# A change to a kernel

A Trainium2 kernel in Tile for eight cores. Each change is traced through the code before it is run; then its result is given, and at the end why.

## The inputs

From the reference program:

~~~python
D_MODEL = 1024
BATCH = 1
SEQ = 512
DEPTH = 2
HEAD_DIM = 64
A_GROUPS = ((128, 1), (512, 4), (2048, 16))
A_HEADS_PER_GROUP = 4
A_HEADS = A_HEADS_PER_GROUP * len(A_GROUPS)
A_WIDTH = A_HEADS * HEAD_DIM
B_HEADS = D_MODEL // HEAD_DIM
B_WIDTH = B_HEADS * HEAD_DIM
N_A = DEPTH // 2
N_B = DEPTH - N_A
D_FF = 2816
CONV_W = 3
ROPE_DIM = HEAD_DIM // 4
ROPE_THETA = 500000.0
BLK = 128
EPS = 1e-6
NEG = -1e30
kernel_name = "yoco_dilated_fox_convffn_trunk"
_drawn_inputs = setup_float32
def setup_float32(seed: int = 0) -> dict:
    key = jax.random.key(0)
    ks = jax.random.split(key, 14)
    def nrm(k, shape, fan_in):
        return jax.random.normal(k, shape, jnp.float32) * fan_in ** -0.5
    return {
        "x": jax.random.normal(ks[0], (BATCH, SEQ, D_MODEL), jnp.float32),
        "norm_gains": 1.0 + 0.05 * jax.random.normal(ks[1], (DEPTH, 4, D_MODEL), jnp.float32),
        "w_qkv_a": nrm(ks[2], (N_A, D_MODEL, 3 * A_WIDTH), D_MODEL),
        "w_o_a": nrm(ks[3], (N_A, A_WIDTH, D_MODEL), A_WIDTH),
        "w_q_b": nrm(ks[4], (N_B, D_MODEL, B_WIDTH), D_MODEL),
        "w_o_b": nrm(ks[5], (N_B, B_WIDTH, D_MODEL), B_WIDTH),
        "kv_norm": 1.0 + 0.05 * jax.random.normal(ks[6], (D_MODEL,), jnp.float32),
        "w_kvf": nrm(ks[7], (D_MODEL, 2 * B_WIDTH + B_HEADS), D_MODEL),
        "b_f": 3.0 + 0.5 * jax.random.normal(ks[8], (B_HEADS,), jnp.float32),
        "w_up": nrm(ks[9], (DEPTH, D_MODEL, 2 * D_FF), D_MODEL),
        "conv_w": nrm(ks[10], (DEPTH, CONV_W, 2 * D_FF), CONV_W),
        "conv_b": 0.01 * jax.random.normal(ks[11], (DEPTH, 2 * D_FF), jnp.float32),
        "w_down": nrm(ks[12], (DEPTH, D_FF, D_MODEL), D_FF),
    }
def setup_float32(seed=0):
    import zlib
    import numpy as np
    out = dict(_drawn_inputs(seed))
    spreads = {}
    factors = {'conv_b': 4.734}
    for name, (base, spread) in spreads.items():
        noise = np.random.default_rng([zlib.crc32(name.encode()), seed]).standard_normal(out[name].shape)
        drawn = base * np.exp(spread * noise) if base else spread * noise
        out[name] = __import__('jax').numpy.asarray(drawn.astype(out[name].dtype))
    for name, factor in factors.items():
        out[name] = (out[name] * factor).astype(out[name].dtype)
    return out
def setup_inputs():
    return {k: jnp.asarray(v).astype(jnp.bfloat16) for k, v in setup_float32(0).items()}
~~~

## The kernel

This version passes the check below. Parts that the changes do not touch are left out, as marked.

~~~python
import numpy as np
import ml_dtypes
from concourse import bass, mybir
from concourse.replica_groups import PhysicalAddress, get_dma_mask_from_physical, logical_to_physical_core_id
BF = mybir.dt.bfloat16
F32 = mybir.dt.float32
ACT = mybir.ActivationFunctionType
ALU = mybir.AluOpType
AX = mybir.AxisListType
ET = mybir.EngineType
P = 128
T = 512
H = 256
D = 1024
KC = 8
OT = 32
FF = 352
EPS = 1e-6
NEG = -1e30
GROUPS = [list(range(8))]
SUBS = ((0, 128), (128, 128), (256, 96))
def input_shard_spec():
    return {}
def _tables():
# ... lines 25 to 28 left out
    def m(q, k, g):
        d = q[:, None] - k[None, :]
        ok = (d >= 0) & (d <= 128) if g == 0 else (d >= 0) & (d % (4 if g == 1 else 16) == 0)
        return np.where(ok, 0.0, NEG)
    for par in range(2):
# ... lines 34 to 56 left out
def kernel(tc, ins, outs):
# ... lines 58 to 68 left out
    with ExitStack() as st:
        wp = st.enter_context(tc.sbuf_pool(name="wp", bufs=1))
        ps = st.enter_context(tc.psum_pool(name="ps", bufs=1))
        def psM(name, dtype=F32):
            return ps.tile([P, 512 if dtype == F32 else 1024], dtype, tag="psM", name=name, bufs=5)
        def psN(name, dtype=F32):
            return ps.tile([P, 512 if dtype == F32 else 1024], dtype, tag="psN", name=name, bufs=3)
        def after(ins, fn):
            with tc.issue_after(ins.ins):
                return fn()
        EXPSET, GELUSET = "natural_log_exp_and_others", "gelu_apprx_tanh_and_others"
        nc.scalar.preload_act_table_set(EXPSET)
        def warm(dst, n, w=512):
            for _ in range(n):
                nc.tensor.matmul(dst[:, 0:w], ident, ones[:, 0:w], start=True, stop=True, skip_group_check=True)
        def sb(shape, dtype, name):
            return wp.tile(shape, dtype, name=name)
# ... lines 86 to 96 left out
        xt_in = [wp.tile([P, D], BF, tag=f"xt{i}", name=f"x{i}") for i in range(4)]
        wqkv = wp.tile([P, KC, 9, 64], BF, tag="wqkv", name="wqkv")
        wq_src = ins["w_qkv_a"][0].rearrange("(c p) (q j f) -> p c q j f", p=P, q=9, j=4)
        def load_x(hf):
            for o in range(2):
                pp = par if o == 0 else 1 - par
                nc.sync.dma_start(out=xt_in[2 * hf + o][:], in_=xv[P * hf:P * hf + P, bass.ds(pp, 1), :].rearrange("u o d -> u (o d)"))
        load_x(0)
# ... lines 105 to 113 left out
        for hf in range(2):
            nc.sync.dma_start(out=xown[hf * OT:(hf + 1) * OT], in_=x[bass.ds(pid * OT + hf * H, OT), :])
        nc.sync.dma_start(out=maskB[:].rearrange("p a b -> p (a b)"), in_=masks_d[bass.ds(par, 1), :, 512:1536].rearrange("o p f -> p (o f)"))
        woAB = wp.tile([P, 8, D], BF, tag="big", bufs=2, name="woAB")
# ... lines 118 to 125 left out
        nc.sync.dma_start(out=cw_in[12:16], in_=ins["conv_b"].rearrange("l (h f) -> (l h) f", h=2)[:, bass.ds(pid * FF, FF)])
        dep_on = [None]
        def late_dma(**kw):
            d = nc.sync.dma_start(**kw)
            if dep_on[0] is not None:
                tc.add_manual_dep(d.ins, dep_on[0].ins.name, mybir.DependencyInfo(mybir.DependencyClass.Sync, mybir.DependencyReason.DATA), reason="defer")
            return d
        wup = [sb([P, KC, 2, FF], BF, f"wup{l}") for l in range(2)]
        wdn = [sb([P, 3, D], BF, f"wdn{l}") for l in range(2)]
        def load_up(l):
            src = ins["w_up"][l].rearrange("(c p) (g f) -> p c g f", p=P, g=2)
            for k in range(0, KC, 4):
                for g in range(2):
                    late_dma(out=wup[l][:, k:k + 4, g], in_=src[:, k:k + 4, g, bass.ds(pid * FF, FF)])
        def load_down(l):
            for s, (o, n) in enumerate(SUBS):
                late_dma(out=wdn[l][0:n, s], in_=ins["w_down"][l][bass.ds(pid * FF + o, n), :])
        wk = sb([P, KC, P], BF, "wk")
# ... lines 144 to 148 left out
        wob = wp.tile([P, 8, D], BF, tag="big", bufs=2, name="wob")
        def load_layer1():
            late_dma(out=sel[:], in_=sel_d[bass.ds(pid, 1)].rearrange("o p f -> p (o f)"))
            kvf = ins["w_kvf"].rearrange("(c p) f -> p c f", p=P)
            late_dma(out=wf[:], in_=kvf[:, :, 2 * D:2 * D + 16])
            late_dma(out=wk[:], in_=kvf[:, :, bass.ds(pid * P, P)])
            late_dma(out=wq[:], in_=ins["w_q_b"][0].rearrange("(c p) f -> p c f", p=P)[:, :, bass.ds(pid * P, P)])
            late_dma(out=wv[:], in_=kvf[:, :, bass.ds(pid * P + D, P)])
            late_dma(out=bf_in[:], in_=ins["b_f"].rearrange("(p o) -> p o", o=1))
        def load_wob():
            late_dma(out=wob[:], in_=ins["w_o_b"][0].rearrange("(c p) f -> p c f", p=P))
# ... lines 160 to 164 left out
        def gain_row(l, n):
            i = (l * 4 + n) * 8
            return gt[:, i:i + 8]
        sqj = sb([P, D], BF, "sqj")
        xT = [wp.tile([P, KC, P], BF, tag=f"xT{i}", name=f"xT{i}") for i in range(4)]
# ... lines 170 to 175 left out
        QKT = [sb([P, 2, P], BF, f"QKT{hf}") for hf in range(2)]
        QKT2 = [sb([P, 2, P], BF, f"QKT2{hf}") for hf in range(2)]
        KO = [sb([64, P], BF, f"KO{hf}") for hf in range(2)]
        SA = [sb([P, 8, 2, 16], BF, f"SA{hf}") for hf in range(2)]
        RA = [sb([P, 8, 2, 16], BF, f"RA{hf}") for hf in range(2)]
        PT0 = [wp.tile([P, 4 + 4 * hf, P], BF, tag="PT", bufs=2, name=f"PT0{hf}") for hf in range(2)]
        h = [sb([P, KC, OT], F32, f"h{hf}") for hf in range(2)]
        for hf in range(2):
            nc.gpsimd.memset(SA[hf][64:128], 0.0)
        def x_transpose(i):
            pt = psN(f"pt{i}", BF)
            for k in range(KC):
                nc.tensor.transpose(pt[:, k * P:(k + 1) * P], xt_in[i][:, k * P:(k + 1) * P], ident)
            nc.vector.tensor_copy(xT[i][:].rearrange("p k t -> p (k t)"), pt[:])
        def x_square(hf, o):
            nc.scalar.activation(sqj[:], xt_in[2 * hf + o][:], ACT.Square, accum_out=ssq0[hf][:, o:o + 1])
        def x_rstd(hf):
            nc.scalar.activation(rstd0[hf][:], ssq0[hf][:], ACT.Ln, bias=epst[:], scale=1.0 / D)
            nc.scalar.activation(rstd0[hf][:], rstd0[hf][:], ACT.Exp, scale=-0.5)
        def fold_qkv(k):
            nc.vector.tensor_scalar(wqkv[:, k], wqkv[:, k], gt[:, k:k + 1], None, ALU.mult)
        pqk, pqv, pqo = {}, {}, {}
        def mm_qk(hf, k):
            nc.tensor.matmul(pqk[hf][:, 0:384], xT[2 * hf][:, k, :], wqkv[:, k, 0:6, :], start=(k == 0), stop=(k == KC - 1))
        def mm_v(hf, k):
            nc.tensor.matmul(pqv[hf][:, 0:192], xT[2 * hf][:, k, :], wqkv[:, k, 6:9, :], start=(k == 0), stop=(k == KC - 1))
        def mm_oth(hf, k):
            nc.tensor.matmul(pqo[hf][:, 0:128], xT[2 * hf + 1][:, k, :], wqkv[:, k, 3:7:3, :], start=(k == 0), stop=(k == KC - 1))
        def evac_qk(hf):
            nc.scalar.activation(qk[hf][:].rearrange("p a b -> p (a b)"), pqk[hf][:, 0:384], ACT.Copy, scale=rstd0[hf][:, 0:1])
        def evac_v(hf):
            nc.scalar.activation(v0[hf][:].rearrange("p a b -> p (a b)"), pqv[hf][:, 0:192], ACT.Copy, scale=rstd0[hf][:, 0:1])
        def evac_oth(hf):
            nc.vector.tensor_scalar(ko[hf][:, 0], pqo[hf][:, 0:64], rstd0[hf][:, 1:2], None, ALU.mult)
            nc.vector.tensor_scalar(vo[hf][:], pqo[hf][:, 64:128], rstd0[hf][:, 1:2], None, ALU.mult)
        def rope_apply(eng, r, i, n, name):
            t1 = sb([P, n, 16], F32, f"t1_{name}")
            t2 = sb([P, n, 16], F32, f"t2_{name}")
            def tab(a, b, c):
                return rope[:, i, a, b:c].unsqueeze(1).to_broadcast([P, n, c - b])
            eng.tensor_tensor(t1[:], r, tab(0, 0, 16), ALU.mult)
            eng.tensor_tensor(t2[:, :, 0:8], r[:, :, 8:16], tab(1, 0, 8), ALU.mult)
            eng.tensor_tensor(t2[:, :, 8:16], r[:, :, 0:8], tab(1, 8, 16), ALU.mult)
            eng.tensor_tensor(r, t1[:], t2[:], ALU.add)
        Ss = {}
        def s_masks(hf):
            mk, w = (maskA, 256) if hf == 0 else (maskB, 512)
            Ss[hf] = [psM(f"S{hf}{i}") for i in range(2)]
            mf = mk[:].rearrange("p a b -> p (a b)")
            for i in (1, 0):
                nc.tensor.matmul(Ss[hf][i][:, 0:w], ident, mf[:, i * w:(i + 1) * w], start=True, stop=False)
        def qk_transpose(hf):
            pt = psN(f"ptq{hf}", BF)
            p2 = psN(f"ptk{hf}", BF)
            nc.tensor.transpose(pt[:, 0:128], qk[hf][:, 0:2, :].rearrange("p a b -> p (a b)"), ident)
            nc.tensor.transpose(pt[:, 128:256], qk[hf][:, 3:5, :].rearrange("p a b -> p (a b)"), ident)
            nc.tensor.transpose(p2[64:128, 0:128], qk[hf][:, 2, :], ident)
            nc.tensor.transpose(p2[64:128, 128:256], qk[hf][:, 5, :], ident)
            nc.tensor.transpose(p2[0:64, 256:384], ko[hf][:, 0, :], ident)
            nc.scalar.copy(QKT[hf][:, 0:2].rearrange("p a b -> p (a b)"), pt[:, 0:256])
            nc.vector.tensor_copy(QKT2[hf][64:128].rearrange("p a b -> p (a b)"), p2[64:128, 0:256])
            nc.vector.tensor_copy(KO[hf][:], p2[0:64, 256:384])
        def s_qk(hf):
            S0, S1 = Ss[hf]
            n = hf + 1
            mms = []
            for g, Q in enumerate((QKT, QKT2)):
                for b in range(n):
                    mms.append((S1[:, (g * n + b) * P:(g * n + b + 1) * P], Q[hf][64:128, 0], Q[b][64:128, 1]))
            for i, a in enumerate(mms):
                nc.tensor.matmul(*a, start=False, stop=(i == len(mms) - 1))
            mms = []
            for b in range(n):
                mms.append((S0[:, 2 * b * P:(2 * b + 1) * P], QKT[hf][0:64, 0], QKT[b][0:64, 1]))
                mms.append((S0[:, (2 * b + 1) * P:(2 * b + 2) * P], QKT[hf][0:64, 0], KO[b][:]))
            for i, a in enumerate(mms):
                nc.tensor.matmul(*a, start=False, stop=(i == len(mms) - 1))
        nm0, pe0, L0, dg0 = {}, {}, {}, {}
        def a_max(hf):
            w = 256 * (hf + 1)
            nm = nm0[hf] = wp.tile([P, 4], F32, tag="nm", bufs=4, name=f"nma{hf}")
            nc.vector.reduce_max(nm[:, 0:1], Ss[hf][1][:, 0:w], axis=AX.X)
            nc.vector.reduce_max(nm[:, 1:2], Ss[hf][0][:, 0:w], axis=AX.X)
            nc.vector.tensor_scalar(nm[:, 2:3], nm[:, 0:1], nm[:, 1:2], -0.125, ALU.max, ALU.mult)
        def a_exp(hf, between=None):
            w = 256 * (hf + 1)
            pe = pe0[hf] = wp.tile([P, 1024], BF, tag="pe", bufs=3, name=f"pea{hf}")
            L = L0[hf] = wp.tile([P, 2], F32, tag="L", bufs=4, name=f"La{hf}")
            for i in (1, 0):
                nc.scalar.activation(pe[:, i * w:(i + 1) * w], Ss[hf][i][:, 0:w], ACT.Exp, bias=nm0[hf][:, 2:3], scale=0.125, accum_out=L[:, i:i + 1])
                if i == 1 and between is not None:
                    between()
        def a_diag(hf):
            L = L0[hf]
            nc.vector.tensor_tensor(L[:, 0:1], L[:, 0:1], L[:, 1:2], ALU.add)
            nc.vector.reciprocal(L[:, 0:1], L[:, 0:1])
            dg = dg0[hf] = wp.tile([P, P], BF, tag="dg", bufs=6, name=f"dga{hf}")
            nc.vector.tensor_scalar(dg[:], ident, L[:, 0:1], None, ALU.mult)
        def a_pT(hf):
            n = 2 * (hf + 1)
            for half in range(2):
                pT = psN(f"pTa{hf}{half}")
                for b in range(n):
                    bb = half * n + b
                    nc.tensor.matmul(pT[:, b * P:(b + 1) * P], pe0[hf][:, bb * P:(bb + 1) * P], dg0[hf][:], start=True, stop=True)
                (nc.vector.tensor_copy if half == 0 else nc.scalar.copy)(PT0[hf][:, half * n:(half + 1) * n], pT[:, 0:n * P].rearrange("p (b q) -> p b q", b=n))
        def a_pv(hf):
            O = psN(f"O{hf}")
            n = hf + 1
            for b in range(n):
                nc.tensor.matmul(O[0:64, 0:P], v0[b][:, 0, :], PT0[hf][:, 2 * b, :], start=(b == 0), stop=False, skip_group_check=True)
                nc.tensor.matmul(O[0:64, 0:P], vo[b][:], PT0[hf][:, 2 * b + 1, :], start=False, stop=(b == n - 1), skip_group_check=True)
            for b in range(n):
                nc.tensor.matmul(O[64:128, 0:P], v0[b][:, 1, :], PT0[hf][:, 2 * n + b, :], start=(b == 0), stop=(b == n - 1), skip_group_check=True)
            for b in range(n):
                nc.tensor.matmul(O[0:64, P:2 * P], v0[b][:, 2, :], PT0[hf][:, 3 * n + b, :], start=(b == 0), stop=(b == n - 1), skip_group_check=True)
            nc.vector.tensor_copy(SA[hf][:, :, 0, :], O[:, 0:P].rearrange("p (s u) -> p s u", s=8))
            return nc.vector.tensor_copy(SA[hf][0:64, :, 1, :], O[0:64, P:2 * P].rearrange("p (s u) -> p s u", s=8))
        class Exchange:
            def __init__(self, hf, items, **kw):
                self.dsts = [d for d, _ in items]
                with tc.collective(replica_groups=GROUPS, shared_outs=self.dsts, sems=len(items), stream=f"half{hf}") as cc:
                    self.cc, self.sems = cc, cc.sems
                    self.incs = [cc.remote_dma_broadcast_einops(d, s, remote_sem=cc.sems[n], **kw) for n, (d, s) in enumerate(items)]
            def wait(self):
                for sem, inc, d in zip(self.sems, self.incs, self.dsts):
                    self.cc.wait_inc(sem, inc, acquire=[d])
        A2A = dict(rearrange="R p S f -> S p R f")
        GATHER = dict(repeat="R p f -> S p R f")
        def a_send(hf):
            return Exchange(hf, [(RA[hf][:].rearrange("p r a f -> p r (a f)"), SA[hf][:].rearrange("p s a f -> p s (a f)"))], **A2A)
        def mix0(hf):
            mix = psN(f"mixa{hf}")
            for m in range(KC):
                for jj in range(4):
                    for a, w in ((0, woA), (1, woB)):
                        rhs = RA[hf][:, 2 * jj:2 * jj + 2, a, :].rearrange("p r u -> p u r")
                        mm = nc.tensor.matmul(mix[:, m * OT:(m + 1) * OT], w[:, jj, m * P:(m + 1) * P], rhs, start=(jj == 0 and a == 0), stop=(jj == 3 and a == 1))
            return mix, mm
        def square_of(src, name):
            sq = wp.tile([P, KC, OT], BF, tag="sq", bufs=3, name=f"sq{name}")
            nc.scalar.activation(sq[:], src, ACT.Square)
            return sq
        def rstd_from(sq, name):
            pm = psN(f"pm{name}")
            for k in range(KC):
                nc.tensor.matmul(pm[:, 0:OT], onesD[:], sq[:, k, :], start=(k == 0), stop=(k == KC - 1))
            r = wp.tile([P, OT], F32, tag="rstd", bufs=4, name=f"rs{name}")
            nc.scalar.activation(r[:], pm[:, 0:OT], ACT.Ln, bias=epst[:])
            return r, nc.scalar.activation(r[:], r[:], ACT.Exp, scale=-0.5)
        XT, R2 = {}, {}
        r2_exp = {}
        hb_last = {}
        def bc(row, ks=slice(0, KC)):
            return row[:, ks].unsqueeze(2).to_broadcast([P, ks.stop - ks.start, OT])
        def rb(r, n):
            return r[:].unsqueeze(1).to_broadcast([P, n, OT])
        halves = (slice(0, 4), slice(4, 8))
        def gather(hf, hb, name):
            XT[hf] = [wp.tile([P, 8, 4 * OT], BF, tag=f"XT{hf}{q}", bufs=1, name=f"XT{name}{q}") for q in range(2)]
            return Exchange(hf, [(XT[hf][q][:], hb[:, ks].rearrange("p k t -> p (k t)")) for q, ks in enumerate(halves)], **GATHER)
        class AddGather:
            def __init__(self, src, hf, l, n, name, g2=None):
                self.src = src[:, 0:H].rearrange("p (k t) -> p k t", k=KC)
                self.hf, self.l, self.n, self.name, self.g2 = hf, l, n, name, g2
                self.hb = wp.tile([P, KC, OT], BF, tag="hb", bufs=3, name=f"hb{name}")
                self.mg = wp.tile([P, KC, OT], F32, tag="mg", bufs=2, name=f"mg{name}")
                if g2 is not None:
                    self.g12 = wp.tile([P, KC], F32, tag="g12", bufs=2, name=f"g12{name}")
                    self.base = wp.tile([P, KC, OT], F32, tag="hg", bufs=2, name=f"hg{name}")
                    self.acc = wp.tile([P, KC, OT], F32, tag="mgg", bufs=2, name=f"mgg{name}")
                    nc.gpsimd.tensor_tensor(self.g12[:], gain_row(l, n), gain_row(*g2), ALU.mult)
                    nc.gpsimd.tensor_tensor(self.base[:], h[hf][:], bc(gain_row(*g2)), ALU.mult)
                else:
                    self.base, self.acc, self.g12 = h[hf], self.mg, gain_row(l, n)
            def square(self):
                self.sq = square_of(self.src, self.name)
                nc.vector.tensor_tensor(self.acc[:], self.src, bc(self.g12), ALU.mult)
            def rstd(self):
                self.r, _ = rstd_from(self.sq, self.name)
            def send(self):
                hf, hb, acc = self.hf, self.hb, self.acc
                for q, ks in enumerate(halves):
                    nc.vector.tensor_tensor(acc[:, ks], acc[:, ks], rb(self.r, 4), ALU.mult)
                    hb_last[hf] = nc.vector.tensor_tensor(hb[:, ks], self.base[:, ks], acc[:, ks], ALU.add)
                self.ex = gather(hf, hb, self.name)
            def update(self):
                hf, mg = self.hf, self.mg
                if self.g2 is not None:
                    nc.vector.tensor_tensor(mg[:], self.src, bc(gain_row(self.l, self.n)), ALU.mult)
                    nc.vector.tensor_tensor(mg[:], mg[:], rb(self.r, KC), ALU.mult)
                eng = nc.vector if self.g2 is not None else nc.gpsimd
                eng.tensor_tensor(h[hf][:], h[hf][:], mg[:], ALU.add)
                self.sq2 = square_of((h[hf] if self.g2 is not None else self.hb)[:], self.name + "n")
            def send_r2(self):
                hf = self.hf
                R = R2[hf] = wp.tile([P, 8, OT], F32, tag=f"R2{hf}", bufs=1, name=f"R2{self.name}")
                r2, r2_exp[hf] = rstd_from(self.sq2, self.name + "n")
                self.ex2 = Exchange(hf, [(R[:], r2[:])], **GATHER)
            def all_but_r2(self):
                self.square()
                self.rstd()
                self.send()
                self.update()
        def r2v(hf):
            return R2[hf][:].rearrange("p r t -> p (r t)")
        def xt_k(hf, k):
            return XT[hf][k // 4][:, :, (k % 4) * OT:(k % 4 + 1) * OT]
        cwt = sb([P, 3, 16], F32, "cwt")
        dgc = [sb([P, 2, 3, P], BF, f"dgc{l}") for l in range(2)]
        def conv_consts():
            pcw = psN("pcw", BF)
            for s, (o, n) in enumerate(SUBS):
                nc.tensor.transpose(pcw[0:n, s * 16:(s + 1) * 16], cw_in[:, o:o + n], ident[0:16, 0:16])
            nc.vector.tensor_copy(cwt[:].rearrange("p a b -> p (a b)")[0:96], pcw[0:96, 0:48])
            nc.vector.tensor_copy(cwt[:].rearrange("p a b -> p (a b)")[96:128, 0:32], pcw[96:128, 0:32])
        def conv_diags(l):
            n = SUBS[2][1]
            for hf in range(2):
                for jx in range(3):
                    i = (l * 3 + jx) * 2 + hf
                    nc.vector.tensor_scalar(dgc[l][0:n, hf, jx, 0:n], ident[0:n, 0:n], cwt[0:n, 2, i:i + 1], None, ALU.mult)
        pus, ap_t, gels = {}, {}, {}
        G = {}
        gi = [None]
        def up(l, hf, sx, half, ks=range(KC)):
            o, n = SUBS[sx]
            key = (hf, sx, half)
            if ks[0] == 0:
                pus[key] = psM(f"pu{l}{hf}{sx}{half}")
            for k in ks:
                mm = nc.tensor.matmul(pus[key][0:n, 0:H], wup[l][:, k, half, o:o + n], xt_k(hf, k), start=(k == 0), stop=(k == KC - 1))
            return mm
        tap = {}
        def conv1(l, hf, sx, half):
            o, n = SUBS[sx]
            cw = [cwt[0:n, sx, (l * 3 + jx) * 2 + half:(l * 3 + jx) * 2 + half + 1] for jx in range(3)]
            nm = f"{l}{hf}{sx}{half}"
            if hf == 0:
                ap_t[sx, half] = wp.tile([P, T + 2], BF, tag=f"ap{sx}{half}", name=f"ap{nm}")
                nc.gpsimd.memset(ap_t[sx, half][:, 0:2], 0.0)
            if (sx, half) == (0, 0):
                G[hf] = wp.tile([P, 3, H], BF, tag=f"G{hf}", name=f"G{l}{hf}")
            t0, t1 = hf * H, (hf + 1) * H
            ap = ap_t[sx, half]
            nc.vector.tensor_tensor(ap[0:n, 2 + t0:2 + t1], pus[hf, sx, half][0:n, 0:H], r2v(hf)[0:n], ALU.mult)
            if sx == 2:
                pc = psM(f"pc{nm}")
                for jx in range(3):
                    nc.tensor.matmul(pc[0:n, 0:H], dgc[l][0:n, half, jx, 0:n], ap[0:n, t0 + jx:t1 + jx], start=(jx == 0), stop=(jx == 2))
                tap[hf, sx, half] = pc
            else:
                ts = tap[hf, sx, half] = [wp.tile([P, H], BF, tag=f"cv{i}", bufs=3, name=f"cv{nm}{i}") for i in range(3)]
                for jx in (2, 1, 0):
                    src = ap[0:n, jx + t0:jx + t1]
                    if jx == 0:
                        nc.vector.tensor_scalar(ts[jx][0:n], src, cw[jx], None, ALU.mult)
                    else:
                        nc.scalar.activation(ts[jx][0:n], src, ACT.Copy, scale=cw[jx])
        def conv2(l, hf, sx, half):
            o, n = SUBS[sx]
            cb = cwt[0:n, sx, 12 + l * 2 + half:13 + l * 2 + half]
            t = tap[hf, sx, half]
            if sx < 2:
                a, b, c = t
                nc.vector.tensor_tensor(c[0:n], c[0:n], b[0:n], ALU.add)
                nc.vector.tensor_tensor(c[0:n], c[0:n], a[0:n], ALU.add)
                t = c
            if half == 0:
                gels[hf, sx] = wp.tile([P, H], BF, tag="gel", bufs=4, name=f"gel{l}{hf}{sx}")
                gi[0] = nc.scalar.activation(gels[hf, sx][0:n], t[0:n, 0:H], ACT.Gelu_apprx_tanh, bias=cb)
            else:
                nc.vector.scalar_tensor_tensor(G[hf][0:n, sx], t[0:n, 0:H], cb, gels[hf, sx][0:n], ALU.add, ALU.mult)
        CH = 2
        SR, RR, pds = {}, {}, {}
        def rs_alloc(l, hf):
            SR[hf] = [wp.tile([P, 8, 8 // CH, OT], BF, tag=f"SR{hf}", bufs=CH, name=f"SR{l}{hf}{c}") for c in range(CH)]
            RR[hf] = [wp.tile([P, 8, 8 // CH * OT], BF, tag=f"RR{hf}", bufs=CH, name=f"RR{l}{hf}{c}") for c in range(CH)]
        def down(l, hf, m, sxs=(0, 1, 2), w=2):
            if sxs[0] == 0:
                pds[hf, m] = psM(f"pd{l}{hf}{m}")
            pd = pds[hf, m]
            for i in range(w):
                for sx in sxs:
                    n = SUBS[sx][1]
                    nc.tensor.matmul(pd[:, i * H:(i + 1) * H], wdn[l][0:n, sx, (m + i) * P:(m + i + 1) * P], G[hf][0:n, sx], start=(sx == 0), stop=(sx == 2))
            if sxs[-1] == 2:
                c, mi = divmod(m, 8 // CH)
                dst = SR[hf][c][:, :, mi:mi + w, :]
                src = pd[:, 0:w * H].rearrange("p (m s t) -> p s m t", m=w, s=8)
                if (m // w) % 2 == 0:
                    return nc.vector.tensor_copy(dst, src)
                return nc.scalar.copy(dst, src)
        def rs(hf):
            return Exchange(hf, [(RR[hf][c][:], SR[hf][c][:].rearrange("p s m t -> p s (m t)")) for c in range(len(SR[hf]))], **A2A)
        def rs_sum(l, hf):
            f = psN(f"f{l}{hf}")
            w = 8 // CH * OT
            for c in range(CH):
                for r in range(8):
                    nc.tensor.matmul(f[:, c * w:(c + 1) * w], ident, RR[hf][c][:, r, :], start=(r == 0), stop=(r == 7), skip_group_check=True)
            return f
        def ffn(l, ag, mixb, pre, mid):
            seq = [(hf, sx, half) for hf in range(2) for sx in range(3) for half in range(2)]
            def u(i):
                up(l, *seq[i])
            def c1(i):
                conv1(l, *seq[i])
            def c2(i):
                conv2(l, *seq[i])
            for q in range(2):
                for half in range(2):
                    up(l, 0, 0, half, range(4 * q, 4 * q + 4))
                if q == 0:
                    ag[0].send_r2()
            u(2)
            ag[0].ex2.wait()
            mixb()
            ag[1].square()
            u(3)
            ag[1].rstd()
            c1(0)
            ag[1].send()
            c1(1)
            ag[1].update()
            u(4)
            ag[1].ex.wait()
            c1(2)
            u(5)
            ag[1].send_r2()
            after(r2_exp[1], lambda: nc.scalar.preload_act_table_set(GELUSET))
            pre()
            c2(0)
            c1(3)
            c2(1)
            u(6)
            ag[1].ex2.wait()
            c1(4)
            c2(2)
            u(7)
            c1(5)
            c2(3)
            c2(4)
            u(8)
            c1(6)
            c2(5)
            u(9)
            c1(7)
            c2(6)
            u(10)
            c1(8)
            c2(7)
            rs_alloc(l, 0)
            rs_alloc(l, 1)
            down(l, 0, 0)
            c1(9)
            down(l, 0, 2)
            c2(8)
            c1(10)
            down(l, 0, 4)
            c2(9)
            down(l, 0, 6)
            rsA = rs(0)
            c2(10)
            after(gi[0], lambda: nc.scalar.preload_act_table_set(EXPSET))
            u(11)
            mid("d0")
            rsA.wait()
            down(l, 1, 0, (0, 1), 1)
            down(l, 1, 1, (0, 1), 1)
            c1(11)
            mid("d1")
            c2(11)
            mid("d2")
            down(l, 1, 0, (2,), 1)
            down(l, 1, 1, (2,), 1)
            mid("d3")
            down(l, 1, 2)
            down(l, 1, 4)
            mid("d4")
            down(l, 1, 6)
            return rs(1)
        K1 = sb([P, T], BF, "K1")
        Q1 = sb([P, T], BF, "Q1")
        VT = [sb([P, H], BF, f"VT{hf}") for hf in range(2)]
# ... lines 561 to 564 left out
        SB = [sb([P, 8, OT], BF, f"SB{hf}") for hf in range(2)]
        RB = [sb([P, 8, OT], BF, f"RB{hf}") for hf in range(2)]
        pk, pq1, pv1, pf = {}, {}, {}, {}
        def proj(dst, w, hf, ks, n=P):
            for k in ks:
                mm = nc.tensor.matmul(dst[0:n, 0:H], w[:, k, :], xt_k(hf, k), start=(k == 0), stop=(k == KC - 1))
            return mm
        def qkv1(hf, send):
            pf[hf], pk[hf], pq1[hf], pv1[hf] = (psM(f"{n}{hf}") for n in ("pf", "pk", "pq1", "pv1"))
            for q in range(2):
                ks = range(4 * q, 4 * q + 4)
                proj(pf[hf], wf, hf, ks, 16)
                mm = proj(pk[hf], wk, hf, ks)
                if q == 0:
                    send()
                proj(pq1[hf], wq, hf, ks)
            proj(pv1[hf], wv, hf, range(KC))
            return mm
        def forget(hf):
            ts = slice(hf * H, (hf + 1) * H)
            nc.vector.tensor_tensor(fz[hf][:], pf[hf][0:16, 0:H], r2v(hf)[0:16], ALU.mult)
            nc.scalar.activation(fa[hf][:], fz[hf][:], ACT.Abs, bias=bfc[:])
            nc.scalar.activation(fa[hf][:], fa[hf][:], ACT.Exp, scale=-1.0)
            nc.scalar.activation(fa[hf][:], fa[hf][:], ACT.Ln, bias=1.0)
            nc.vector.tensor_tensor(K1[:, ts], pk[hf][:, 0:H], r2v(hf), ALU.mult)
            nc.vector.tensor_scalar(fm[hf][:], fz[hf][:], bfc[:], 0.0, ALU.add, ALU.min)
            nc.vector.tensor_tensor(Q1[:, ts], pq1[hf][:, 0:H], r2v(hf), ALU.mult)
            init = 0.0 if hf == 0 else fc[0][:, H - 1:H]
            nc.vector.tensor_tensor_scan(fc[hf][:], fm[hf][:], fa[hf][:], init, ALU.add, ALU.subtract)
            nc.vector.tensor_copy(crow[0:16, ts], fc[hf][:])
            nc.vector.tensor_tensor(crow[32:48, ts], fc[hf][:], crow[0:16, ts], ALU.subtract)
            nc.vector.tensor_tensor(VT[hf][:], pv1[hf][:, 0:H], r2v(hf), ALU.mult)
        def v_transpose(hf):
            pvt = psN(f"pvt{hf}", BF)
            for i in range(2):
                nc.tensor.transpose(pvt[:, i * P:(i + 1) * P], VT[hf][:, i * P:(i + 1) * P], ident)
            nc.scalar.copy(V1[:, 2 * hf:2 * hf + 2].rearrange("p i d -> p (i d)"), pvt[:, 0:H])
        Sx, nmx, pex, Lx, dgx, PTx, o1 = {}, {}, {}, {}, {}, {}, {}
        def sA(i):
            W = (i + 1) * P
            if i == 0:
                Sx[0] = [S[:, 256:384] for S in Sx[1]]
            else:
                Sx[i] = [psM(f"S1{i}{hd}") for hd in range(2)]
            for hd in range(2):
# ... lines 610 to 615 left out
        def sS(i):
            W = (i + 1) * P
            for hd in range(2):
                nc.tensor.matmul(Sx[i][hd][:, 0:W], sel[:, hd * P:(hd + 1) * P], crow[:, 0:W], start=False, stop=(i != 1))
        def sB(i):
            W = (i + 1) * P
            nm = wp.tile([P, 4], F32, tag="nm", bufs=4, name=f"nmb{i}")
            for hd in range(2):
                nc.vector.reduce_max(nm[:, hd:hd + 1], Sx[i][hd][:, 0:W], axis=AX.X)
            nc.vector.tensor_scalar(nm[:, 0:2], nm[:, 0:2], -0.125, None, ALU.mult)
            nmx[i] = nm
        def sX(i):
            W = (i + 1) * P
            nm = nmx[i]
            pe = wp.tile([P, 2, 512], BF, tag="pe", bufs=3, name=f"peb{i}")
            L = wp.tile([P, 2], F32, tag="L", bufs=4, name=f"Lb{i}")
            for hd in range(2):
                nc.scalar.activation(pe[:, hd, 0:W], Sx[i][hd][:, 0:W], ACT.Exp, bias=nm[:, hd:hd + 1], scale=0.125, accum_out=L[:, hd:hd + 1])
            pex[i], Lx[i] = pe, L
        def sC(i):
            nc.vector.reciprocal(Lx[i][:], Lx[i][:])
            dgx[i] = []
            for hd in range(2):
                dg = wp.tile([P, P], BF, tag="dg", bufs=6, name=f"dgb{i}{hd}")
                nc.vector.tensor_scalar(dg[:], ident, Lx[i][:, hd:hd + 1], None, ALU.mult)
                dgx[i].append(dg)
        def sD(tiles):
            blocks = [(i, b) for i in tiles for b in range(i + 1)]
            PT = wp.tile([P, 2, 4, P], BF, tag="PT", bufs=2, name=f"PT{tiles[0]}")
            for i in tiles:
                PTx[i] = PT[:, :, 2:3] if i == 0 else PT
            for hd in range(2):
                pT = psM(f"pTc{tiles[0]}{hd}")
                for n, (i, b) in enumerate(blocks):
                    nc.tensor.matmul(pT[:, n * P:(n + 1) * P], pex[i][:, hd, b * P:(b + 1) * P], dgx[i][hd][:], start=True, stop=True)
                nb = len(blocks)
                (nc.vector.tensor_copy if hd == 0 else nc.scalar.copy)(PT[:, hd, 0:nb], pT[:, 0:nb * P].rearrange("p (b q) -> p b q", b=nb))
        def sE(tiles):
            hf = tiles[0] // 2
            if hf not in o1:
                o1[hf] = psN(f"o1{hf}")
            for i in tiles:
                c = (i % 2) * P
                for hd in range(2):
                    for b in range(i + 1):
                        nc.tensor.matmul(o1[hf][hd * 64:(hd + 1) * 64, c:c + P], V1[:, b, hd * 64:(hd + 1) * 64], PTx[i][:, hd, b, :],
                                         start=(b == 0), stop=(b == i), skip_group_check=True)
            c0, n = min(tiles) % 2, len(tiles)
            return nc.vector.tensor_copy(SB[hf][:, 4 * c0:4 * c0 + 4 * n, :], o1[hf][:, c0 * P:(c0 + n) * P].rearrange("p (s t) -> p s t", t=OT))
        def mix1(hf):
            mix = psN(f"mixb{hf}")
            for m in range(KC):
                for r in range(8):
                    mm = nc.tensor.matmul(mix[:, m * OT:(m + 1) * OT], wob[:, r, m * P:(m + 1) * P], RB[hf][:, r, :], start=(r == 0), stop=(r == 7))
            return mix
        def b_send(hf):
            return Exchange(hf, [(RB[hf][:], SB[hf][:])], **A2A)
        with tc.manual_schedule(engines={ET.PE, ET.DVE, ET.Activation}):
            pg = psN("pg", BF)
            nc.tensor.transpose(pg[:, 0:72], gains_in[:], ident[0:72, 0:72])
            nc.vector.tensor_copy(gt[:], pg[:, 0:72])
            x_transpose(0)
            x_transpose(1)
            for k in range(KC):
                fold_qkv(k)
            x_square(0, 0)
            x_square(0, 1)
            x_rstd(0)
            for hf in range(2):
                pqk[hf], pqv[hf], pqo[hf] = psM(f"pqk{hf}"), psM(f"pqv{hf}"), psM(f"pqo{hf}")
                if hf == 0:
                    for k in range(KC):
                        mm_oth(0, k)
                        mm_qk(0, k)
# ... lines 690 to 696 left out
            x_transpose(2)
            qk_transpose(0)
            x_square(1, 0)
            s_qk(0)
# ... lines 701 to 703 left out
            for k in range(KC):
                mm_qk(1, k)
            px = psN("px", BF)
            for k in range(KC):
                nc.tensor.transpose(px[:, k * 64:(k + 1) * 64], xown[:, k * P:(k + 1) * P], ident[0:64, 0:64])
            pxv = px[:, 0:512].rearrange("p (k f t) -> p k f t", k=8, f=2)
            for hf in range(2):
                nc.vector.tensor_copy(h[hf][:], pxv[:, :, hf])
            x_square(1, 1)
            x_rstd(1)
            a_diag(0)
            for k in range(KC):
                mm_oth(1, k)
            a_pT(0)
            evac_qk(1)
            for k in range(KC):
                mm_v(1, k)
            a_last = a_pv(0)
            xa = a_send(0)
            evac_oth(1)
            rope_apply(nc.gpsimd, ko[1][:, :, 0:16], 3, 1, "o1")
            rope_apply(nc.vector, qk[1][:, :, 0:16], 2, 6, "q1")
            evac_v(1)
            s_masks(1)
            qk_transpose(1)
            s_qk(1)
            xa.wait()
            conv_consts()
            a_max(1)
            mix, _ = mix0(0)
            ag = {0: AddGather(mix, 0, 0, 1, "m0a", (0, 2))}
            a_exp(1, ag[0].square)
            ag[0].rstd()
            a_diag(1)
            ag[0].send()
            a_pT(1)
            ag[0].update()
            a_pv(1)
            xa = a_send(1)
            ag[0].ex.wait()
            dep_on[0] = a_last
            load_up(0)
            conv_diags(0)
            def mixb0():
                xa.wait()
                mix, _ = mix0(1)
                ag[1] = AddGather(mix, 1, 0, 1, "m0b", (0, 2))
            def pre0():
                dep_on[0] = hb_last[1]
                load_down(0)
                load_layer1()
                load_wob()
            def fold1(ws):
                for w in ws:
                    for k in range(KC):
                        g = gain_row(1, 0) if w is wq else gt[:, 64:72]
                        nc.vector.tensor_scalar(w[:, k], w[:, k], g[:, k:k + 1], None, ALU.mult)
            def ffn_sum(l, hf, n, name):
                f = rs_sum(l, hf)
                ag[hf] = AddGather(f, hf, l, n, name)
                ag[hf].square()
            def mid0(at):
                if at == "d2":
                    ffn_sum(0, 0, 3, "e0a")
                elif at == "d3":
                    ag[0].rstd()
                    ag[0].send()
                elif at == "d4":
                    ag[0].update()
                    fold1([wf, wk])
            rsB = ffn(0, ag, mixb0, pre0, mid0)
# ... lines 775 to 796 left out
            ag[1].ex.wait()
            dep_on[0] = qkv1(1, ag[1].send_r2)
            load_up(1)
            load_down(1)
# ... lines 801 to 815 left out
            xb.wait()
            mix = mix1(0)
            ag[0] = AddGather(mix, 0, 1, 1, "m1a", (1, 2))
            ag[0].square()
            sX(2)
# ... lines 821 to 831 left out
            oall = {1: wp.tile([OT, 2, 8, 512], BF, tag="big", bufs=2, name="oall1")}
            for r in range(8):
                nc.vector.memset(oall[1][:, :, r], 0.0)
            def mixb1():
                xb.wait()
                mix = mix1(1)
                ag[1] = AddGather(mix, 1, 1, 1, "m1b", (1, 2))
            orow = {0: wp.tile([OT, D], BF, tag="xt0", name="orowA")}
            tail = wp.tile([OT, 2, D], F32, tag="wqkv", name="tail")
            htok, fg = tail[:, 0], tail[:, 1]
            grow = wp.tile([OT, D], BF, tag="xt2", name="grow")
            fin = {}
            def pre1():
                nc.scalar.dma_start(out=grow[:], in_=ins["norm_gains"][1, 3:4, :].to_broadcast([OT, D]))
            def mid1(at):
                if at == "d0":
                    hb2 = wp.tile([P, KC, OT], BF, tag="hb", bufs=3, name="hb2")
                    nc.gpsimd.tensor_copy(hb2[:], h[1][:])
                    ph = psN("ph", BF)
                    for k in range(KC):
                        nc.tensor.transpose(ph[0:OT, k * P:(k + 1) * P], hb2[:, k, :], ident)
                    nc.scalar.copy(htok, ph[0:OT, :])
                elif at == "d2":
# ... lines 855 to 857 left out
                    fin["mg"] = wp.tile([P, KC, OT], F32, tag="mg", bufs=2, name="mgfa")
                    nc.vector.tensor_tensor(fin["mg"][:], fin["src"], bc(gain_row(1, 3)), ALU.mult)
                elif at == "d3":
                    r, _ = rstd_from(fin["sq"], "fa")
                    mg = fin["mg"]
                    hb = fin["hb"] = wp.tile([P, KC, OT], BF, tag="hb", bufs=3, name="hbfa")
                    nc.vector.tensor_tensor(mg[:], mg[:], rb(r, KC), ALU.mult)
                    nc.vector.tensor_tensor(hb[:], h[0][:], mg[:], ALU.add)
                elif at == "d4":
                    po = psN("po", BF)
                    for k in range(KC):
                        nc.tensor.transpose(po[0:OT, k * P:(k + 1) * P], fin["hb"][:, k, :], ident)
# ... lines 870 to 886 left out
        oall[0] = wp.tile([OT, 8, D], BF, tag="big", bufs=2, name="oall0")
# ... lines 888 to 910 left out
        orow[1] = wp.tile([OT, 2, 512], BF, tag="xt3", name="orowB")
        for q in range(2):
            cs = slice(q * 512, (q + 1) * 512)
            nc.vector.scalar_tensor_tensor(orow[1][:, q], fg[:, cs], rf[:], htok[:, cs], ALU.mult, ALU.add)
        to_root([orow[1][:, q] for q in range(2)], [oall[1][:, q] for q in range(2)])
        for q in range(2):
            nc.sync.dma_start(out=out[0, H:T].rearrange("(r p) d -> p r d", r=8)[:, :, q * 512:(q + 1) * 512], in_=oall[1][:, q])
~~~

## The check

Each version is built for the chip and then run in the instruction-level simulator with its race detector on. The run must end, and the outputs must be finite and agree with the reference within bounds. A version can fail by a data race, a semaphore race, a deadlock, NaN or inf, wrong values, a read of memory that it has not written, or a refusal by the build. The simulator fills memory that was never written with NaN and refuses most reads of bytes that still belong to an earlier tile. Tile gives a tile its slot at its first write; tiles of one tag take their slots in the order in which the code first writes them, while other ready work may be reordered; a deadlock over slots is found when the kernel is built.

## Change 1, to the kernel above

~~~diff
--- before.py
+++ after.py
@@ -224,8 +224,9 @@
             mf = mk[:].rearrange("p a b -> p (a b)")
             for i in (1, 0):
                 nc.tensor.matmul(Ss[hf][i][:, 0:w], ident, mf[:, i * w:(i + 1) * w], start=True, stop=False)
-        def qk_transpose(hf):
+        def qk_transpose(hf, wn=0):
             pt = psN(f"ptq{hf}", BF)
+            warm(psN(f"scr{hf}"), wn)
             p2 = psN(f"ptk{hf}", BF)
             nc.tensor.transpose(pt[:, 0:128], qk[hf][:, 0:2, :].rearrange("p a b -> p (a b)"), ident)
             nc.tensor.transpose(pt[:, 128:256], qk[hf][:, 3:5, :].rearrange("p a b -> p (a b)"), ident)
@@ -271,10 +272,12 @@
             nc.vector.reciprocal(L[:, 0:1], L[:, 0:1])
             dg = dg0[hf] = wp.tile([P, P], BF, tag="dg", bufs=6, name=f"dga{hf}")
             nc.vector.tensor_scalar(dg[:], ident, L[:, 0:1], None, ALU.mult)
-        def a_pT(hf):
+        def a_pT(hf, wn=0):
             n = 2 * (hf + 1)
             for half in range(2):
                 pT = psN(f"pTa{hf}{half}")
+                if half == 0:
+                    warm(pT, wn)
                 for b in range(n):
                     bb = half * n + b
                     nc.tensor.matmul(pT[:, b * P:(b + 1) * P], pe0[hf][:, bb * P:(bb + 1) * P], dg0[hf][:], start=True, stop=True)
@@ -304,8 +307,9 @@
         GATHER = dict(repeat="R p f -> S p R f")
         def a_send(hf):
             return Exchange(hf, [(RA[hf][:].rearrange("p r a f -> p r (a f)"), SA[hf][:].rearrange("p s a f -> p s (a f)"))], **A2A)
-        def mix0(hf):
+        def mix0(hf, wn=0):
             mix = psN(f"mixa{hf}")
+            warm(mix, wn)
             for m in range(KC):
                 for jj in range(4):
                     for a, w in ((0, woA), (1, woB)):
@@ -398,11 +402,12 @@
         pus, ap_t, gels = {}, {}, {}
         G = {}
         gi = [None]
-        def up(l, hf, sx, half, ks=range(KC)):
+        def up(l, hf, sx, half, ks=range(KC), wn=0):
             o, n = SUBS[sx]
             key = (hf, sx, half)
             if ks[0] == 0:
                 pus[key] = psM(f"pu{l}{hf}{sx}{half}")
+                warm(pus[key], wn)
             for k in ks:
                 mm = nc.tensor.matmul(pus[key][0:n, 0:H], wup[l][:, k, half, o:o + n], xt_k(hf, k), start=(k == 0), stop=(k == KC - 1))
             return mm
@@ -425,22 +430,24 @@
                     nc.tensor.matmul(pc[0:n, 0:H], dgc[l][0:n, half, jx, 0:n], ap[0:n, t0 + jx:t1 + jx], start=(jx == 0), stop=(jx == 2))
                 tap[hf, sx, half] = pc
             else:
-                ts = tap[hf, sx, half] = [wp.tile([P, H], BF, tag=f"cv{i}", bufs=3, name=f"cv{nm}{i}") for i in range(3)]
+                ts = tap[hf, sx, half] = [wp.tile([P, H], BF, tag=f"cv{i}", bufs=5 if i == 2 else 3, name=f"cv{nm}{i}") for i in range(3)]
                 for jx in (2, 1, 0):
                     src = ap[0:n, jx + t0:jx + t1]
                     if jx == 0:
                         nc.vector.tensor_scalar(ts[jx][0:n], src, cw[jx], None, ALU.mult)
                     else:
                         nc.scalar.activation(ts[jx][0:n], src, ACT.Copy, scale=cw[jx])
+        def conv_add(hf, sx, half):
+            n = SUBS[sx][1]
+            if sx < 2:
+                a, b, c = tap[hf, sx, half]
+                nc.vector.tensor_tensor(c[0:n], c[0:n], b[0:n], ALU.add)
+                nc.vector.tensor_tensor(c[0:n], c[0:n], a[0:n], ALU.add)
+                tap[hf, sx, half] = c
         def conv2(l, hf, sx, half):
             o, n = SUBS[sx]
             cb = cwt[0:n, sx, 12 + l * 2 + half:13 + l * 2 + half]
             t = tap[hf, sx, half]
-            if sx < 2:
-                a, b, c = t
-                nc.vector.tensor_tensor(c[0:n], c[0:n], b[0:n], ALU.add)
-                nc.vector.tensor_tensor(c[0:n], c[0:n], a[0:n], ALU.add)
-                t = c
             if half == 0:
                 gels[hf, sx] = wp.tile([P, H], BF, tag="gel", bufs=4, name=f"gel{l}{hf}{sx}")
                 gi[0] = nc.scalar.activation(gels[hf, sx][0:n], t[0:n, 0:H], ACT.Gelu_apprx_tanh, bias=cb)
@@ -485,28 +492,34 @@
                 conv2(l, *seq[i])
             for q in range(2):
                 for half in range(2):
-                    up(l, 0, 0, half, range(4 * q, 4 * q + 4))
+                    up(l, 0, 0, half, range(4 * q, 4 * q + 4), 8 if q == half == 0 else 0)
                 if q == 0:
                     ag[0].send_r2()
+            def ca(i):
+                conv_add(*seq[i])
             u(2)
             ag[0].ex2.wait()
+            c1(0)
+            c1(1)
             mixb()
             ag[1].square()
+            ca(0)
             u(3)
             ag[1].rstd()
-            c1(0)
+            ca(1)
             ag[1].send()
-            c1(1)
+            c1(2)
+            u(4)
             ag[1].update()
-            u(4)
             ag[1].ex.wait()
-            c1(2)
+            ca(2)
+            c1(3)
             u(5)
             ag[1].send_r2()
             after(r2_exp[1], lambda: nc.scalar.preload_act_table_set(GELUSET))
             pre()
             c2(0)
-            c1(3)
+            ca(3)
             c2(1)
             u(6)
             ag[1].ex2.wait()
@@ -521,17 +534,21 @@
             c2(5)
             u(9)
             c1(7)
+            ca(6)
             c2(6)
             u(10)
             c1(8)
+            ca(7)
             c2(7)
             rs_alloc(l, 0)
             rs_alloc(l, 1)
             down(l, 0, 0)
             c1(9)
+            ca(8)
             down(l, 0, 2)
             c2(8)
             c1(10)
+            ca(9)
             down(l, 0, 4)
             c2(9)
             down(l, 0, 6)
@@ -662,8 +679,9 @@
                                          start=(b == 0), stop=(b == i), skip_group_check=True)
             c0, n = min(tiles) % 2, len(tiles)
             return nc.vector.tensor_copy(SB[hf][:, 4 * c0:4 * c0 + 4 * n, :], o1[hf][:, c0 * P:(c0 + n) * P].rearrange("p (s t) -> p s t", t=OT))
-        def mix1(hf):
+        def mix1(hf, wn=0):
             mix = psN(f"mixb{hf}")
+            warm(mix, wn)
             for m in range(KC):
                 for r in range(8):
                     mm = nc.tensor.matmul(mix[:, m * OT:(m + 1) * OT], wob[:, r, m * P:(m + 1) * P], RB[hf][:, r, :], start=(r == 0), stop=(r == 7))
@@ -725,18 +743,18 @@
             rope_apply(nc.vector, qk[1][:, :, 0:16], 2, 6, "q1")
             evac_v(1)
             s_masks(1)
-            qk_transpose(1)
+            qk_transpose(1, 3)
             s_qk(1)
             xa.wait()
             conv_consts()
             a_max(1)
-            mix, _ = mix0(0)
+            mix, _ = mix0(0, 2)
             ag = {0: AddGather(mix, 0, 0, 1, "m0a", (0, 2))}
             a_exp(1, ag[0].square)
             ag[0].rstd()
             a_diag(1)
             ag[0].send()
-            a_pT(1)
+            a_pT(1, 6)
             ag[0].update()
             a_pv(1)
             xa = a_send(1)
@@ -749,7 +767,7 @@
                 mix, _ = mix0(1)
                 ag[1] = AddGather(mix, 1, 0, 1, "m0b", (0, 2))
             def pre0():
-                dep_on[0] = hb_last[1]
+                dep_on[0] = r2_exp[1]
                 load_down(0)
                 load_layer1()
                 load_wob()
~~~

### Trace

1. The diff, in order.
   - `qk_transpose` takes `wn` and warms a new psN tile `scr{hf}`.
   - `a_pT` warms its first `pT`; `mix0` warms `mix`; `up` warms `pus[key]` when `ks[0] == 0`.
   - `conv1`: tag `cv2` goes from 3 to 5 slots.
   - The two adds leave `conv2` for `conv_add`, which stores `c` back in `tap`.
   - `ffn`: the first `up` gets 8 warm matmuls; `c1(0)` to `c1(3)` move earlier; `u(4)` precedes `ag[1].update()`; `ca(i)` calls are added.
   - `mix1` takes `wn`, default 0.
   - Call sites: `qk_transpose(1, 3)`, `mix0(0, 2)`, `a_pT(1, 6)`.
   - `pre0`: `dep_on[0]` becomes `r2_exp[1]`.

2. Operands of `warm`. It issues `matmul(dst[:, 0:512], ident, ones[:, 0:512], start=True, stop=True, skip_group_check=True)`. Every new destination is F32 [128, 512], exactly one 2 KiB bank, within the one-bank output limit. `ident` and `ones` are set in unprinted lines; `warm` was defined with default width 512 against that same `ones`, but no printed line shows its width. Nothing printed contradicts it.

3. Do the warm values leak into results? In `up` the group in that bank opens with `start=(k == 0)`, which by the Trainium skill's PSUM page clears the bits of the bank and overwrites. The half-1 group interleaved with it sits in another psM tile, hence another bank. In `mix0` each 32-column group begins with `start=(jj == 0 and a == 0)` and completes its eight matmuls before the next group starts; columns 256 to 511 keep warm data, but `AddGather` reads `src[:, 0:H]`. In `a_pT(1)` n = 4, so all 512 columns are overwritten with `start=True`. No leak. All these matmuls run on TensorE, whose matmuls start and complete in program order by the skill's TensorE page, so the real write lands after the warm one.

4. Slots of psN (3). For hf = 0, `warm(..., 0)` writes nothing, so `scr0` never reaches a first write and takes no slot. For hf = 1 the first writes run scr1, ptq1, ptk1: the call creates `pt` before scr1, but the slot follows the first write. The previous three are pTa00, pTa01 and O0; they are released by a VectorE copy, a ScalarE copy and the two `SA` copies, all earlier in code than `qk_transpose(1)`. scr1 has only PE writers and no reader, so its release needs only those three matmuls. Next come pcw, mixa0, pm, pTa10, pTa11, O1. Could pTa11 wait for mixa0, whose last reader is in `update` after `a_pT(1)`? VectorE does the pTa10 copy, then `update`; the pTa10 matmuls precede pTa11 on PE, and pTa11 is copied by ScalarE. So even if pTa11 took mixa0's slot, VectorE reaches the freeing read without needing pTa11. No cycle.

5. Slots of psM (5) in `ffn`. First writes: pu0, pu1, pu2, pu3, pu4, pu5, pu6, pc4, pu7, pc5 and so on, the same sequence as before. pu5 needs pu0's slot, released by the VectorE multiply of `c1(0)`, which now comes before `mixb()`. pu6 needs `c1(1)`, pc4 needs `c1(2)`, pu7 needs `c1(3)`; each stands earlier in code than its claimant. Every move makes a release earlier. The eight warm matmuls write pu0 at its first claim, ahead of its first real matmul.

6. Coverage of the moved adds. `seq` gives sx 0 and 1 at i = 0 to 3 and 6 to 9; sx 2 at 4, 5, 10, 11. Calls to `ca` are 0, 1, 2, 3, 6, 7, 8, 9: exactly those with three taps. Does each precede its `c2`? `ca(0)`, `ca(1)`, `ca(2)` and `ca(3)` all stand before `c2(1)`, with `ca(0)` before `c2(0)`; `ca(6)` is directly before `c2(6)`, `ca(7)` before `c2(7)`, `ca(8)` before `c2(8)`, `ca(9)` before `c2(9)`. Each also follows its `c1`: `c1(8)` then `ca(7)`, `c1(9)` then `ca(8)`, `c1(10)` then `ca(9)`. So `t[0:n, 0:H]` in `conv2` always meets a tile, never the list, and `ca` never sees a PSUM tile. Layer 1 refills every key of `tap` in `conv1` before `ca`.

7. Slots of the taps. cv0 and cv1 live from `c1(i)` to `ca(i)`. First trips: c1(0), c1(1), ca(0), ca(1), c1(2), ca(2), c1(3), ca(3): at most 2 of 3. Later: c1(6), c1(7), ca(6), c1(8), ca(7), c1(9), ca(8), ca(9): at most 2. cv2 lives until `c2(i)`: 0, 1, 2, 3 are all written before `c2(0)`, so four are live, against 5 slots; with the old 3 this would have blocked ScalarE at the fourth, so the enlargement is what closes it. The later ones: c1(6) comes after `c2(3)`, and at most three are live afterwards. Growth is 2 × 512 = 1024 bytes per partition; the total cannot be formed from the printed lines.

8. Inputs of the moved `c1`. `c1(0)` reads `pus[0,0,0]`, finished in the q loop, and `r2v(0)`, written remotely and acquired by `ag[0].ex2.wait()` just above. The `ap_t` memset on GpSimd reuses a slot whose last readers in layer 0 are the `c1(6)` to `c1(9)` taps, all earlier. `G[0]` is only created there; its first write stays in `c2(1)`. `c1(2)` and `c1(3)` follow `u(2)` and `u(3)`.

9. Cross-core order. Could `c1(0)` ahead of `mixb()` hold back something another core needs for `ex2`? `ag[0].send_r2()` is issued before `c1(0)` on every core and needs nothing from half 1. `xa`, in layer 0, was sent before `ffn`. `ag[1].send()` precedes `ag[1].ex.wait()`, and between them stand only `c1(2)`, `u(4)` and `update`, fed by half 0 and local data. No cycle; each exchange keeps its own wait.

10. Activation tables. The moved ScalarE work in `c1` is `ACT.Copy`, which the skill's ScalarE page lists as filler in every set. Ln and Exp of `ag[1].send_r2()` still precede the GELUSET preload, and every Gelu comes after it.

11. `dep_on[0] = r2_exp[1]`. `ag[1].send_r2()` runs before `pre()`, so the key exists and holds the ScalarE Exp instruction, already used through `.ins` by `after`. Does that Exp need any deferred load? It needs `sq2`, from h and mixa1, thus not `wdn`, `wk` or `wob`. The consumers come later, `down` being the first, and their data dependencies remain. `wob` takes the second slot of "big" beside `woAB`, independent of this edge. The loads merely start later.

12. Weighing. The riskiest new access is the fourth live cv2 tile written at `c1(3)` before `c2(0)` frees one; `bufs=5 if i == 2 else 3` closes it. Next is scr1 in the three-slot psN ring, closed by its lacking any reader. What remains uncertain is the unprinted width of `ones` and the unformed space total. The forecast is that the version passes.

Verdict before the run: it passes the check (chance of passing: 90 in 100).

### Result

The version passed the check.

## Why change 1 passed

A near version deadlocked:

~~~text
concourse.bass_interp.DeadlockException: Deadlock detected!
Tile ap1000_1688 (needed by I-1689, InstMemset from kernel.py::421) is waiting for a slot of tag 'ap00' of pool 'wp' (bufs=1); all of that tag's slots are held by ap0000_667.
Tile ap1001_1698 (needed by I-1699, InstMemset from kernel.py::421) is waiting for a slot of tag 'ap01' of pool 'wp' (bufs=1); all of that tag's slots are held by ap0001_677.
Tile ap1010_1814 (needed by I-1815, InstMemset from kernel.py::421) is waiting for a slot of tag 'ap10' of pool 'wp' (bufs=1); all of that tag's slots are held by ap0010_793.
[cut]
~~~

From that version to this one (the hunks that bear on the fault; 3 others are left out):

~~~diff
--- before.py
+++ after.py
@@ -431,5 +431,5 @@
                 tap[hf, sx, half] = pc
             else:
-                ts = tap[hf, sx, half] = [wp.tile([P, H], BF, tag=f"cv{i}", bufs=3, name=f"cv{nm}{i}") for i in range(3)]
+                ts = tap[hf, sx, half] = [wp.tile([P, H], BF, tag=f"cv{i}", bufs=5 if i == 2 else 3, name=f"cv{nm}{i}") for i in range(3)]
                 for jx in (2, 1, 0):
                     src = ap[0:n, jx + t0:jx + t1]
@@ -438,13 +438,15 @@
                     else:
                         nc.scalar.activation(ts[jx][0:n], src, ACT.Copy, scale=cw[jx])
+        def conv_add(hf, sx, half):
+            n = SUBS[sx][1]
+            if sx < 2:
+                a, b, c = tap[hf, sx, half]
+                nc.vector.tensor_tensor(c[0:n], c[0:n], b[0:n], ALU.add)
+                nc.vector.tensor_tensor(c[0:n], c[0:n], a[0:n], ALU.add)
+                tap[hf, sx, half] = c
         def conv2(l, hf, sx, half):
             o, n = SUBS[sx]
             cb = cwt[0:n, sx, 12 + l * 2 + half:13 + l * 2 + half]
             t = tap[hf, sx, half]
-            if sx < 2:
-                a, b, c = t
-                nc.vector.tensor_tensor(c[0:n], c[0:n], b[0:n], ALU.add)
-                nc.vector.tensor_tensor(c[0:n], c[0:n], a[0:n], ALU.add)
-                t = c
             if half == 0:
                 gels[hf, sx] = wp.tile([P, H], BF, tag="gel", bufs=4, name=f"gel{l}{hf}{sx}")
@@ -494,4 +496,6 @@
                 if q == 0:
                     ag[0].send_r2()
+            def ca(i):
+                conv_add(*seq[i])
             u(2)
             ag[0].ex2.wait()
@@ -500,6 +504,8 @@
             mixb()
             ag[1].square()
+            ca(0)
             u(3)
             ag[1].rstd()
+            ca(1)
             ag[1].send()
             c1(2)
@@ -507,4 +513,5 @@
             ag[1].update()
             ag[1].ex.wait()
+            ca(2)
             c1(3)
             u(5)
~~~

The riskiest place is `c1(3)`, which now stands before `c2(0)`. The queues of ScalarE and VectorE follow the code under `manual_schedule`, so four tap sets can be wanted before any `conv2` has run. In the near version every cv tag had 3 slots and the adds sat in `conv2`. `c1(0)`, `c1(1)` and `c1(2)` took all three. The fourth cv2 tile needed the Gelu of `c2(0)`, which is later on ScalarE; the fourth cv0 needed an add of `c2(0)`, which is later on VectorE. Neither could come.

Two edits close this. `ca(0)`, `ca(1)` and `ca(2)` before `c1(3)` free cv0 and cv1, so at most two are live. `bufs=5 if i == 2 else 3` covers the four cv2 tiles that live until `conv2`. Either alone would leave a tag short (not run).

The message names other tiles: `ap1000_1688`, `ap1001_1698` and `ap1010_1814`, layer 1 tiles waiting on layer 0 tiles such as `ap0000_667`. These are likely the downstream victims: layer 0's later taps still have to read those tiles and cannot run. No cv tile stands in the printed part of the message; whether the cut part names one cannot be seen. The deciding rule, that a tile takes a slot at its first write in code order, comes from the check's text; the slot counts come from the code.

The trace in hindsight. The forecast was right. Step 7 decided it: it counted four live cv2 tiles against 5 slots, at most two cv0 and cv1 tiles against 3, and said that the old 3 would have blocked ScalarE at the fourth. The near version's deadlock fits that. Recounted, cv2 from `c1(6)` on peaks at two, within the trace's bound of three. Step 6, on the coverage of `ca`, supports it.

One sentence of step 5, "Every move makes a release earlier", is too wide: it holds for the moved `c1` calls, while moving `u(4)` ahead of `ag[1].update()` moves a claim, not a release; this is harmless, since the two are work of different engines.

Step 2 rested on the left-out width of `ones`, and step 7 on a space total that could not be formed. The pass settles both for the build and the simulator. Nothing was run on a chip.

To carry over. When producers move ahead of the consumers that free their tiles under a manual engine order, count the live tiles per tag at the earliest consumer. Count each tag separately, since one may be released by an early add and another only by the final read.
